# A change to a kernel

A Trainium2 kernel in raw Bass. Each change is traced through the code before it is run; then its result is given, and at the end why.

## The inputs

From the reference program:

~~~python
D_MODEL = 1024
BATCH = 1
SEQ = 256
DEPTH = 1
GLA_HEADS = 4
GLA_DK = 64
GLA_DV = 128
GLA_GATE_RANK = 16
GLA_GATE_TEMP = 16.0
GLA_CHUNK = 64
SWA_HEADS = 8
SWA_KV_HEADS = 2
SWA_HEAD_DIM = 64
SWA_WINDOW = 128
SWA_BLOCK = 128
PEER_HEADS = 8
PEER_N_KEYS = 128
PEER_N_EXPERTS = PEER_N_KEYS * PEER_N_KEYS
PEER_QUERY_DIM = 256
PEER_TOPK = 16
PEER_TOKEN_BLOCK = 128
RMS_EPS = 1e-6
GLA_QK_WIDTH = GLA_HEADS * GLA_DK
GLA_WIDTH = GLA_HEADS * GLA_DV
SWA_WIDTH = SWA_HEADS * SWA_HEAD_DIM
SWA_KV_WIDTH = SWA_KV_HEADS * SWA_HEAD_DIM
MIX_WIDTH = GLA_WIDTH + SWA_WIDTH
IN_WIDTH = 2 * GLA_QK_WIDTH + GLA_WIDTH + GLA_GATE_RANK + GLA_WIDTH + SWA_WIDTH + 2 * SWA_KV_WIDTH
DEPTH_2 = 2
N_HEADS = 8
HEAD_DIM = D_MODEL // N_HEADS
Q_LORA = 256
KV_LORA = 128
IDX_HEADS = 8
IDX_DIM = 64
IDX_TOPK_MAX = 256
N_KV_GROUPS = 2
HEADS_PER_GROUP = N_HEADS // N_KV_GROUPS
CMP_LEN = 32
CMP_STRIDE = 16
CMP_HID = 256
SLC_BLK = 64
N_SLC_MAX = 16
WIN = 512
D_FF = 4 * D_MODEL
Q_BLK = 128
def setup_inputs(seed=0):
    out = dict(first_inputs(seed))
    for name, value in second_inputs(seed + 1).items():
        if name != "x":
            out[name + "_2"] = value
    return out
def setup_inputs(seed=0):
    import zlib
    import numpy as np
    out = dict(_drawn_inputs(seed))
    spreads = {}
    factors = {'norm2_g': 3.291,
     'b_gla_alpha': 2.944,
     'gla_norm_g': 3.818,
     'swa_norm_g': 3.269,
     'g_attn_2': 2.708,
     'g_mlp_2': 15.709,
     'a_g_q_lat_2': 3.11,
     'a_g_kv_lat_2': 8.0,
     'a_g_k_idx_2': 3.164,
     'g_kv_shared_2': 200.0,
     'cmp_pos_k_2': 28.37,
     'g_final_2': 175.449,
     'cmp_pos_v_2': 64.0}
    for name, (base, spread) in spreads.items():
        noise = np.random.default_rng([zlib.crc32(name.encode()), seed]).standard_normal(out[name].shape)
        drawn = base * np.exp(spread * noise) if base else spread * noise
        out[name] = __import__('jax').numpy.asarray(drawn.astype(out[name].dtype))
    for name, factor in factors.items():
        out[name] = (out[name] * factor).astype(out[name].dtype)
    return out
~~~

## The kernel

This version passes the check below. Parts that the changes do not touch are left out, as marked.

~~~python
from contextlib import ExitStack
import concourse.bass as bass
from concourse import mybir
ALU = mybir.AluOpType
ACT = mybir.ActivationFunctionType
F32 = mybir.dt.float32
BF16 = mybir.dt.bfloat16
F32R = mybir.dt.float32r
U32 = mybir.dt.uint32
I32 = mybir.dt.int32
AX = mybir.AxisListType.X
P = 128
T = 256
TT = T // P
D = 1024
# ... lines 16 to 18 left out
RING = 4
# ... lines 20 to 24 left out
SH, SD = 8, 64
PH, NKEY, TOPK = 8, 128, 16
NH, HD = 8, 128
IH, IDIM, ITOP = 8, 64, 64
QL = 256
NB = 32
CL, CS, NCMP = 32, 16, 15
HID = 256
FF = 4096
# ... lines 34 to 40 stand in the diff
    _n += _k
NSLOT = _n
MOD = 6 * C
ARING = 4
GATED_FROM = 40
GROUPS = T // 4
_USES = [("w_in", 18), ("w_out", 8), ("peer_q", 16), ("peer_u", 128), ("a_in", 4), ("q_idx", 2), ("a_o", 8),
         ("mlp0", 32), ("kv", 12), ("b_in", 8), ("b_o", 8), ("mlp1", 32)]
USE, _n = {}, 0
# ... lines 50 to 62 stand in the diff
        _n[_sem] += _k
XSPLIT = {n: i for i, n in enumerate(["w_out", "a_o", "b_in", "b_o"])}
RAW = {n: C * i for i, n in enumerate(["mlp0", "kv", "mlp1"])}
KV_TILES = (0, 1, 2, 3, 4, 5, 8, 9, 6, 7, 10, 11)
BODY = 8
_COLS = [("b_ada", 48), ("n1", 8), ("n2", 8), ("b_alpha", 2), ("gla_g", 4), ("swa_g", 4), ("fin", 8),
         ("attn", 16), ("mlp", 16), ("q_lat", 2), ("kv_lat", 1), ("k_idx", 1), ("kv_sh", 8), ("fin2", 8),
         ("pos_k", 32), ("pos_v", 32)]
COL, _n = {}, 0
for _name, _k in _COLS:
    COL[_name] = _n
    _n += _k
NCOL = _n
NORMS = ["n1", "gla", "swa", "n2", "fin", "attn0", "lat", "mlp0", "attn1", "mlp1", "fin2"]
NORM = {n: i + 1 for i, n in enumerate(NORMS)}
SQUARED = {n: i + 1 for i, n in enumerate(n for n in NORMS if n not in ("fin", "attn0", "lat", "mlp0", "attn1", "mlp1"))}
def attention_units():
    units = [("swa", tt, j + 4 * half, 0, True, True) for tt in range(TT) for j in range(4) for half in range(2)]
    units += [("dsa", tt, h, 0, True, True) for tt in range(TT) for h in range(NH)]
    units += [("nsa", tt, h, b, b == 0, b == 1) for half in range(2) for b in range(2) for tt in range(TT)
              for h in range(half * NH // 2, (half + 1) * NH // 2)]
    return units
UNITS = attention_units()
SPAN = {k: (min(i for i, u in enumerate(UNITS) if u[0] == k), 1 + max(i for i, u in enumerate(UNITS) if u[0] == k))
        for k in ("swa", "dsa", "nsa")}
OUTNO, _outs = [], {}
for _u in UNITS:
    OUTNO.append(_outs.setdefault(_u[:3], len(_outs)))
NSA_OUT = OUTNO[SPAN["nsa"][0]]
SEMS = """c_loaded x_loaded cols_loaded small_loaded xn_ready h_scaled h_chunks h2_sq h2_sum h2_scaled h2_hi h2_lo consts_made casts_made c_silu ada_used chain_dve chain_act chain_pool slots_used evacs alr_psum
alr_copied z_psum squares sums roots normed la_parts ex_ready ex_done gla_ops kl_psum kl_copied gla_scores
gla_scores_masked state_psum states_ready intra_psum inter_psum intra_copied gla_o_ready gla_done att_inverse att_prebias chosen gates_done att_scored
att_biased att_max att_exp att_normed att_transposed att_copied att_pv att_out peer_scored peer_copied
# ... lines 96 to 105 stand in the diff
        def sb(name, shape, dt=F32, offset=None):
            size = {F32: 4, F32R: 4, BF16: 2}[dt]
            for k in shape[1:]:
                size *= k
            assert offset is not None or place["next"] + size <= nc.sbuf_usable_end
            if offset is None:
                offset = place["next"]
                place["next"] += -(-size // 64) * 64
            where[name] = offset
            return nc.alloc_sbuf_tensor_at(name, shape, dt, offset=offset)
        where = {}
        s = {n: ctx.enter_context(nc.semaphore(n)) for n in SEMS}
        slot_full = [ctx.enter_context(nc.semaphore(f"slot_full{k}")) for k in range(RING)]
        ada_first = [ctx.enter_context(nc.semaphore(f"ada_first{k}")) for k in range(C)]
        ada_full = [ctx.enter_context(nc.semaphore(f"ada_full{k}")) for k in range(ARING)]
        ring = sb("ring", [P, RING, D])
        ring_lo = sb("ring_lo", [P, RING, D], F32R, where["ring"])
        ring_hi = sb("ring_hi", [P, 2, D], F32R)
        big = sb("big", [P, NKEY, T])
        XT = sb("XT", [P, C, T])
        Xh, Xl = sb("Xh", [P, C, T], F32R), sb("Xl", [P, C, T], F32R)
        scr = sb("scr", [P, 2 * D])
        sq = sb("sq", [P, C, T])
        R = sb("R", [P, 3 * T])
        tk = sb("tk", [P, 2304])
        ones = sb("ones", [P, P])
        ident = sb("ident", [P, P])
# ... lines 133 to 139 left out
        sinks = sb("sinks", [P, SH])
        bigf = big[:, :, :].rearrange("p a b -> p (a b)")
# ... lines 142 to 164 left out
        fin_row = sb("fin_row", [P, D], F32, where["Xh"])
        scratch = sb("scratch", [P, TT, D], F32, where["Xl"])
        out_rows = sb("out_rows", [P, TT, D], F32, where["sq"])
        def area_r(name, *dims):
            n = dims[0] * dims[1]
            offset = where["big"] + 4 * at["back"]
# ... lines 171 to 210 left out
        qT, oT = area("back", NH, T), area("back", NH, T)
        small = area("back", C, 32)
        cq, ckv, ki = area("back", 2, T), area("back", T), area("back", T)
        qi, qa = area("back", 4, T), area("back", NH, T)
        ckvT = area("back", TT, P)
        wi = area("back", TT, IH)
# ... lines 217 to 223 stand in the diff
        hid = area("back", 2, 2, 2 * NCMP)
        hgelu = area("back", 2, HID)
        hx = area("back", 2, NH, 16)
# ... lines 227 to 245 left out
        def slot(n):
            return ring[:, n % RING, :]
# ... lines 248 to 293 left out
        halves = (slice(0, 512), slice(512, D))
        def split_high(act, name, k, g=None):
            n = SLOT[name] + k
            act.wait_ge(slot_full[n % RING], tick(g, BODY // RING * 16, 16 * (n // RING + 1)))
            act.wait_ge(s["slots_used"], tick(g, BODY, n - 1))
            for half in halves:
                nc.scalar.activation(ring_hi[:, n % 2, half], ring[:, n % RING, half], ACT.Copy).then_inc(s["split_hi"], 1)
        def split_low(eng, api, name, k, g=None):
            n = SLOT[name] + k
            for j, half in enumerate(halves):
                eng.wait_ge(s["split_hi"], tick(g, 2 * BODY, 2 * (SPLIT[name] + k) + j + 1))
                api.tensor_tensor(ring_lo[:, n % RING, half], ring[:, n % RING, half],
                                  ring_hi[:, n % 2, half], ALU.subtract).then_inc(s[LOW[name][0]], 1)
        block = ctx.enter_context(nc.Block())
        @block.sync
        def _(sp):
            for dst, src, sem in ((cols[:, :], cols_d, "cols_loaded"), (relb[0:NB, :], relb_d, "small_loaded"),
# ... lines 311 to 314 left out
            for k in range(RING):
                if k < 2:
                    sp.wait_ge(s["ada_used"], 8 + 4 * k)
                sp.dma_start(ring[:, k, :], weights_d[k, :, :]).then_inc(slot_full[k], 16)
            with sp.Fori(1, NSLOT // RING) as g:
                for k in range(RING):
                    sp.wait_ge(s["slots_used"], g * RING + (k + 1 - RING))
# ... lines 322 to 329 left out
        def _(pool):
# ... lines 331 to 335 left out
            for n_row in range(2 * C):
                pool.dma_start(mod_row(n_row), ada_d[n_row, :, :]).then_inc(ada_first[n_row // 2], 16)
# ... lines 338 to 363 left out
            nc.gpsimd.memset(big[:, mid_hi:NKEY, :], 1.0).then_inc(s["ones_set"], 1)
# ... lines 365 to 373 left out
            pool.wait_ge(s["slots_used"], SLOT["peer_q"])
# ... lines 375 to 384 left out
            pool.dma_start(small, small_d[:, :, 16:48]).then_inc(s["bias_loaded"], 16)
# ... lines 386 to 402 left out
            nc.gpsimd.affine_select(out=Bt, in_=Bt, compare_op=ALU.is_ge, fill=NEG, base=P,
                                    pattern=[[0, NH], [-1, T]], channel_multiplier=1).then_inc(s["bias_ready"], 1)
# ... lines 405 to 411 left out
            pool.wait_ge(s["bias_ready"], 1)
            for tt in range(TT):
# ... lines 414 to 417 left out
                nc.gpsimd.affine_select(out=score[:, tt, 0:n_key], in_=score[:, tt, 0:n_key], compare_op=ALU.is_ge,
                                        fill=NEG, base=tt * P, pattern=[[-1, n_key]],
                                        channel_multiplier=1).then_inc(s["causal_done"], 1)
            u0, u1 = SPAN["dsa"]
            for u in range(u0, u1):
                tt, h = UNITS[u][1:3]
                L = keys_of(u)
                pool.wait_ge(s["chosen"], tt + 1)
                if u >= u0 + 4:
                    pool.wait_ge(s["att_exp"], u - 3)
# ... lines 428 to 433 stand in the diff
            pool.wait_ge(s["gates_done"], 1)
            for u in range(*SPAN["nsa"]):
                _, tt, h, b = UNITS[u][:4]
# ... lines 437 to 440 left out
            add_squares("mlp1")
            pool.wait_ge(s["slots_used"], SLOT["mlp1"])
            pool.dma_start(fin_row[:, :], fin_row_d.partition_broadcast(P)).then_inc(s["weights_row_loaded"], 16)
        @block.tensor
        def _(pe):
            mm = nc.tensor.matmul
            def wait_slot(n):
                pe.wait_ge(slot_full[n % RING], 16 * (n // RING + 1))
            def project(n, e, rhs):
# ... lines 450 to 455 left out
                last.then_inc(s["slots_used"], 1)
            def project_tokens(n, e, lhs, copied=None):
# ... lines 458 to 461 left out
                for tt in range(TT):
                    for c in range(C):
                        last = mm(entry(e)[:, tt * P:(tt + 1) * P], lhs[:, c, tt * P:(tt + 1) * P],
                                  slot(n)[:, c * P:(c + 1) * P], start=(c == 0), stop=(c == C - 1))
                        if copied and c == 0 and tt == 0:
                            last.then_inc(s["slots_used"], 1)
                last.then_inc(s["slots_used"], 1)
# ... lines 469 to 473 left out
            def split_ready(name, k, half, g):
                sem, before = LOW[name]
                pe.wait_ge(s[sem], tick(g, 2 * BODY, 2 * (before + k) + half + 1))
# ... lines 477 to 480 left out
            def up_slot(name, k, e, g, per_round, x=None, xs=(Xh, Xl)):
# ... lines 482 to 489 left out
                last.then_inc(s["slots_used"], 1)
            def raw_slot(name, between):
# ... lines 492 to 499 left out
                last.then_inc(s["slots_used"], 1)
            def one_sum(name):
                pe.wait_ge(s["sum_ready"], ("mlp0", "mlp1").index(name) + 1)
# ... lines 503 to 508 left out
            def down_slot(name, k, xh, xl, g):
# ... lines 510 to 514 left out
                last.then_inc(s["slots_used"], 1)
            def token_slot(name, k, xh, xl, g):
# ... lines 517 to 525 left out
                last.then_inc(s["slots_used"], 1)
# ... lines 527 to 534 left out
            def attend(kind, query, keys, values, extra=None, between=None):
                u0, u1 = SPAN[kind]
# ... lines 537 to 550 left out
                def open_bank(w):
                    bank, half = (w - NSA_OUT) % 2, (w - NSA_OUT) // 8
                    pe.wait_ge(s["att_out"], NSA_OUT + 6 * half + (bank + 1 if half else 0))
# ... lines 554 to 672 left out
            def first_query():
# ... lines 674 to 680 left out
                last.then_inc(s["slots_used"], 1)
# ... lines 682 to 720 left out
            def open_acc():
                for b in range(2 * 4):
                    last = mm(paccf[:, b * T:(b + 1) * T], zeros[:, 0:P], zeros[:, :], start=(b % 2 == 0), stop=False,
                              skip_group_check=True)
                return last
            def close_acc():
                for b in range(2 * 4):
                    last = mm(paccf[:, b * T:(b + 1) * T], zeros[:, 0:P], zeros[:, :], start=False, stop=True,
                              skip_group_check=True)
# ... lines 730 to 739 left out
            def latent_slot(i, ready):
# ... lines 741 to 746 left out
                last.then_inc(s["slots_used"], 1)
# ... lines 748 to 770 left out
            last.then_inc(s["slots_used"], 1)
# ... lines 772 to 789 left out
            for i in range(2):
# ... lines 791 to 796 left out
                last.then_inc(s["slots_used"], 1)
# ... lines 798 to 801 left out
            last.then_inc(s["ckv_psum"], 1)
            pe.wait_ge(s["q_copied"], 1)
# ... lines 804 to 807 left out
            last.then_inc(s["slots_used"], 1)
            pe.wait_ge(s["ckv_copied"], 1)
            pe.wait_ge(s["qabs_copied"], 1)
            attend("dsa", lambda u: qa[:, UNITS[u][2], UNITS[u][1] * P:(UNITS[u][1] + 1) * P],
                   lambda u: ckv[:, 0:keys_of(u)], lambda u: (slice(0, P), [ckvT[:, k, :] for k in range(TT)]))
            pe.wait_ge(s["att_out"], OUTNO[SPAN["dsa"][1] - 1] + 1)
# ... lines 814 to 817 left out
            last.then_inc(s["slots_used"], 1)
            for i in range(C):
                up_slot("a_o", i, USE["a_o"] + i, None, 0, "a_o" if i == 0 else None)
            def down(name, k, g):
                done = 0 if name == "mlp0" else FF // P
                pe.wait_ge(s["act_tiles"], tick(g, 4, done + k // BODY * 4 + k % 4 + 1))
# ... lines 824 to 827 left out
            def residual_rows(product):
                for c in range(C):
                    pe.wait_ge(s["evacs"], USE[product] + c + 1)
                    for tt in range(TT):
                        at0 = tt * D + c * P
                        mm(paccf[:, at0:at0 + P], XT[:, c, tt * P:(tt + 1) * P], ident[:, :], start=(c % 4 == 0), stop=False,
                           skip_group_check=True)
            def last_rows(name, k):
                n = SLOT[name] + k
                for tt in range(TT):
                    rows = slice(tt * P, (tt + 1) * P)
                    xh, xl = act_h[:, k % 4, rows], act_l[:, k % 4, rows]
# ... lines 840 to 846 left out
            def mlp(name):
                if name == "mlp0":
                    open_acc()
                raw_slot(name, lambda c: None)
                one_sum(name)
                for k in range(1, 4):
                    up_slot(name, k, USE[name] + k, None, 4, None, raw_x[name])
                if name == "mlp1":
                    residual_rows("b_o")
                for k in range(4, 8):
                    down(name, k, None)
                with pe.Fori(1, FF // P // 4 - (name == "mlp1")) as g:
                    for k in range(4):
                        up_slot(name, k, USE[name] + k, g, 4, None, raw_x[name])
                    for k in range(4, 8):
                        down(name, k, g)
                if name == "mlp0":
                    close_acc()
                else:
                    k0 = 2 * FF // P - BODY
                    for k in range(k0, k0 + 4):
                        up_slot(name, k, USE[name] + k // BODY * 4 + k % 4, None, 4, None, raw_x[name])
                    for k in range(k0 + 4, k0 + 7):
                        down(name, k, None)
                    pe.wait_ge(s["act_tiles"], 2 * FF // P)
                    last_rows(name, k0 + 7)
            mlp("mlp0")
# ... lines 874 to 877 left out
            pe.wait_ge(s["hs_ready"], C)
            for i in range(4):
                project_tokens(SLOT["kv_t"] + i, USE["kv"] + 8 + i, HS, "w2_copied" if i == 0 else None)
# ... lines 881 to 885 left out
            last.then_inc(s["gate_psum"], 1)
            for kv in range(2):
                name = ("w1k", "w1v")[kv]
# ... lines 889 to 903 stand in the diff
                    for j in range(2):
                        last = nc.tensor.transpose(paccf[:, 1024 + (2 * kv + j) * 32:1024 + (2 * kv + j) * 32 + 2 * NCMP],
                                                   hgelu[0:2 * NCMP, kv, j * P:(j + 1) * P],
                                                   ident[0:2 * NCMP, 0:2 * NCMP])
                last.then_inc(s["hid_psum"], 1)
            def compressed():
                pe.wait_ge(s["hid_spread"], 1)
                for j in range(2):
                    last = mm(paccf[:, 0:2 * NCMP], w2s[:, j * P:(j + 1) * P], hid[:, 0, j, :], start=(j == 0), stop=(j == 1))
                for j in range(2):
                    last = mm(paccf[:, 512:512 + P], hx[:, j, :, :], w2s[:, T + j * P:T + (j + 1) * P],
                              start=(j == 0), stop=(j == 1))
                last.then_inc(s["w2_psum"], 1)
            def cmp_scores(h):
                pe.wait_ge(s["evacs"], USE["b_in"] + h + 1)
# ... lines 919 to 924 left out
            for i in range(C):
                up_slot("b_in", i, USE["b_in"] + i, None, 0, "b_in" if i == 0 else None)
                if i == 0:
                    hidden_turned()
                elif i == 1:
# ... lines 930 to 964 left out
        def _(act):
# ... lines 966 to 970 left out
            def f(out, in_, func, **k):
                return nc.scalar.activation(out, in_, func, **k)
# ... lines 973 to 977 left out
            def raw_high(name, c):
                col, at0 = raw_gain[name]
                f(raw_x[name][0][:, c, :], XT[:, c, :], ACT.Copy, scale=column(col, at0 + c)).then_inc(s["raw_hi"], 1)
            def raw_square(name, c):
                f(sq[:, c, :], XT[:, c, :], ACT.Square).then_inc(s["raw_sq"], 1)
            def x_high(x, j):
                f(Xh[:, 4 * j:4 * j + 4, :], x, ACT.Copy).then_inc(s["x_hi"], 1)
# ... lines 985 to 987 left out
            def evac(n_slot, dst, src, **k):
                act.wait_ge(s["slots_used"], n_slot + 1)
                f(dst, src, k.pop("func", ACT.Copy), **k).then_inc(s["evacs"], 1)
            def attend(kind, out_of, between=None):
                u0, u1 = SPAN[kind]
                Sx, Px, PTx = (Ssw, Psw, PTsw) if kind == "swa" else (Sb, Pb, PTb)
                def exps(u):
                    wid = keys_of(u) + (1 if kind == "swa" else 0)
                    act.wait_ge(s["att_max"], u + 1)
                    if u >= 4:
                        act.wait_ge(s["att_transposed"], u - 3)
                    f(Px[:, u % 4, 0:wid], Sx[:, u % 4, 0:wid], ACT.Exp, bias=stats[:, u % 4:u % 4 + 1],
                      accum_out=stats[:, 4 + u % 4:5 + u % 4]).then_inc(s["att_exp"], 1)
                def copies(u):
                    act.wait_ge(s["att_transposed"], u + 1)
                    if kind == "nsa" and u == u0 + 4:
                        act.wait_ge(s["cmp_t"], 1)
                        f(pcT, paccf[:, 1280:1536].rearrange("p (a b) -> p a b", a=TT), ACT.Copy).then_inc(s["cmp_t_copied"], 1)
                    if u >= 2:
                        act.wait_ge(s["att_pv"], u - 1)
                    f(PTx[:, u % 2, 0:keys_of(u)], turned_psum(u)[:, 0:keys_of(u)],
                      ACT.Copy).then_inc(s["att_copied"], 1)
                def outs(u):
                    if UNITS[u][5]:
                        rows, dst = out_of(u)
                        w = OUTNO[u]
                        act.wait_ge(s["att_pv"], u + 1)
# ... lines 1015 to 1026 stand in the diff
            act.dma_start(XT[:, :, :], xT_d).then_inc(s["x_loaded"], 16)
            act.wait_ge(s["casts_made"], 1)
            act.wait_ge(s["c_loaded"], 16)
            f(cs, cs, ACT.Silu).then_inc(s["c_silu"], 1)
# ... lines 1031 to 1033 left out
            for h in range(NH):
                act.wait_ge(s["row_psum"], h + 1)
                f(brow[:, h, :], row_bank(h)[:, 0:BROW], ACT.Copy).then_inc(s["row_copied"], 1)
# ... lines 1037 to 1042 left out
            f(alr[0:16, :], pm[0:16, 0:T], ACT.Copy).then_inc(s["alr_copied"], 1)
# ... lines 1044 to 1078 left out
            f(klT, paccf[:, 512:1024].rearrange("p (a b c) -> p a b c", a=HP, b=TT), ACT.Copy).then_inc(s["kl_copied"], 1)
# ... lines 1080 to 1134 left out
            def expert_tile(k, g=None):
                act.wait_ge(s["slots_used"], tick(g, BODY, SLOT["peer_u"] + k + 1))
                dst = big[:, k, :] if g is None else big[:, bass.ds(g * BODY + k, 1), :]
                f(dst, entry(USE["peer_u"] + k), ACT.Gelu).then_inc(s["evacs"], 1)
            def gated_tile(k, place, g=None):
                act.wait_ge(s["slots_used"], tick(g, BODY, SLOT["peer_u"] + k + 1))
                act.wait_ge(s["weighted"], tick(g, BODY, k - GATED_FROM + 1))
                f(place, entry(USE["peer_u"] + k), ACT.Gelu).then_inc(s["evacs"], 1)
            def value_slice(k, g=None):
                src = big[:, k, :] if g is None else big[:, bass.ds(g * BODY + k, 1), :]
                f(vh[:, k % 2, :], src, ACT.Copy).then_inc(s["slice_hi"], 1)
# ... lines 1146 to 1180 left out
            f(scr[:, 0:D], paccf[:, 0:D], ACT.Copy).then_inc(s["acc_copied"], 1)
# ... lines 1182 to 1186 left out
            def latent_square(i):
                act.wait_ge(s["slots_used"], SLOT["a_in"] + i + 1)
# ... lines 1189 to 1197 left out
            f(wi, pm[:, 0:TT * IH].rearrange("p (a b) -> p a b", a=TT), ACT.Copy,
              scale=float(IH) ** -0.5 * float(IDIM) ** -0.5).then_inc(s["widx_copied"], 1)
            for i in range(TT * IH):
# ... lines 1201 to 1204 left out
                f(rel[:, i % 4, 0:(tt + 1) * P], score_psum(i)[:, 0:(tt + 1) * P], ACT.Relu).then_inc(s["rel_relu"], 1)
            for i in range(2):
                act.wait_ge(s["slots_used"], SLOT["uq"] + i + 1)
                last = f(qT[:, 4 * i:4 * i + 4, :], pacc[:, 4 * i:4 * i + 4, :], ACT.Copy)
            last.then_inc(s["q_copied"], 1)
            act.wait_ge(s["ckv_psum"], 1)
# ... lines 1211 to 1221 stand in the diff
                    raw_high(name, i)
                    raw_square(name, i)
                    if i + 2 < C:
                        split_high(act, product, i + 2)
                    else:
                        split_high(act, name, i + 2 - C)
            def mlp(name, x_no, tiles):
                root(NORM[name])
                def hidden_tile(k, g=None):
                    j, done = k % 4, (k // BODY) * 4 + k % 4
                    act.wait_ge(s["evacs"], tick(g, 4, USE[name] + done + 1))
                    f(act_t[:, j, :], relu_t[:, j, :], ACT.Square)
                    f(act_h[:, j, :], relu_t[:, j, :], ACT.Square).then_inc(s["act_hi"], 1)
                with act.Fori(0, FF // P // 4 - 1) as g:
                    for k in range(BODY):
                        split_high(act, name, k + 2, g)
                        if k < 4:
                            hidden_tile(k, g)
                for k in range(2 * FF // P - BODY, 2 * FF // P):
                    if k + 2 < 2 * FF // P:
                        split_high(act, name, k + 2)
                    if k % BODY < 4:
                        hidden_tile(k)
            after_product("a_o", "mlp0")
            mlp("mlp0", 4, 0)
            split_high(act, "kv", 0)
# ... lines 1248 to 1251 left out
            split_high(act, "kv", 1)
            root(NORM["attn1"])
            for i in range(2, 8):
                split_high(act, "kv", i)
            for kv in range(2):
                act.wait_ge(s["windows_ready"], 2 * kv + 2)
                f(xk_h[:, kv, :, :], xk[:, kv, :, :], ACT.Copy).then_inc(s["xk_hi"], 1)
# ... lines 1259 to 1276 stand in the diff
            split_high(act, "b_in", 0)
            split_high(act, "b_in", 1)
            hidden(1)
            for i in range(C):
                if i + 2 < C:
                    split_high(act, "b_in", i + 2)
                evac(SLOT["b_in"] + i, qT[:, i, :], entry(USE["b_in"] + i), scale=float(HD) ** -0.5)
                if i == 0:
                    act.wait_ge(s["hid_psum"], 1)
                    f(hid.rearrange("p a b c -> p (a b) c"),
                      paccf[:, 1024:1024 + P].rearrange("p (a c) -> p a c", c=32)[:, :, 0:2 * NCMP], ACT.Copy)\
                        .then_inc(s["hid_copied"], 1)
                elif i == 1:
                    act.wait_ge(s["w2_psum"], 1)
# ... lines 1291 to 1299 stand in the diff
                elif i == 21:
                    act.wait_ge(s["att_out"], NSA_OUT + NH)
                    x_high(oT[:, 0:4, :], 0)
            attend("nsa", lambda u: (slice(0, P), oT[:, UNITS[u][2], UNITS[u][1] * P:(UNITS[u][1] + 1) * P]), nsa_between)
            act.wait_ge(s["att_out"], OUTNO[SPAN["nsa"][1] - 1] + 1)
            x_high(oT[:, 4:8, :], 1)
            after_product("b_o", "mlp1")
            mlp("mlp1", 6, 32)
            act.wait_ge(s["roots"], NORM["mlp1"])
# ... lines 1309 to 1316 left out
        def _(dve):
# ... lines 1318 to 1323 left out
            def x_low(name, x, j):
                dve.wait_ge(s["x_hi"], 2 * XSPLIT[name] + j + 1)
                v.tensor_tensor(Xl[:, 4 * j:4 * j + 4, :], x, Xh[:, 4 * j:4 * j + 4, :], ALU.subtract)\
# ... lines 1327 to 1336 left out
            def attend(kind, bias, filler=None):
                u0, u1 = SPAN[kind]
                Sx, Px = (Ssw, Psw) if kind == "swa" else (Sb, Pb)
                def logits(u):
                    L = keys_of(u)
                    dve.wait_ge(s["att_scored"], u + 1)
                    if u >= 4:
                        dve.wait_ge(s["att_exp"], u - 3)
                    bias(u, Sx[:, u % 4, 0:L], score_psum(u)[:, 0:L])
                    dve.wait_ge(s["att_biased"], u + 1)
                    wid = L + (1 if kind == "swa" else 0)
                    v.reduce_max(stats[:, u % 4:u % 4 + 1], Sx[:, u % 4, 0:wid], AX, negate=True)\
                        .then_inc(s["att_max"], 1)
                def normed(u):
                    dve.wait_ge(s["att_exp"], u + 1)
                    inverse = v.reciprocal(stats[:, 8 + u % 4:9 + u % 4], stats[:, 4 + u % 4:5 + u % 4])
                    if kind == "nsa":
                        inverse.then_inc(s["att_inverse"], 1)
                        return
                    step(inverse)
                    pr = Px[:, u % 4, 0:keys_of(u)]
                    v.tensor_scalar(pr, pr, stats[:, 8 + u % 4:9 + u % 4], None, ALU.mult).then_inc(s["att_normed"], 1)
                for st in range(u0, u1 + 1):
                    if st < u1:
                        logits(st)
                    if u0 <= st - 1:
                        normed(st - 1)
                    if filler is not None:
                        filler(st - u0)
# ... lines 1366 to 1483 left out
            def raw_low(name, c):
                col, at0 = raw_gain[name]
                dve.wait_ge(s["raw_hi"], RAW[name] + c + 1)
                v.scalar_tensor_tensor(raw_x[name][1][:, c, :], XT[:, c, :], column(col, at0 + c), raw_x[name][0][:, c, :],
                                       ALU.mult, ALU.subtract).then_inc(s["raw_lo"], 1)
            def raw_residual(product, name):
                for i in range(C):
                    e = USE[product] + i
                    dve.wait_ge(s["slots_used"], SLOT[product] + i + 1)
# ... lines 1493 to 1506 left out
            def residual(name, gate=None):
                for i in range(C):
# ... lines 1509 to 1511 left out
                    dve.wait_ge(s["slots_used"], SLOT[name] + i + 1)
# ... lines 1513 to 1526 left out
            for i in range(C):
# ... lines 1528 to 1530 left out
                dve.wait_ge(s["slots_used"], SLOT["w_out"] + i + 1)
# ... lines 1532 to 1563 left out
            for i in range(2 * PH):
                h, half = i // 2, i % 2
# ... lines 1566 to 1598 left out
            v.tensor_tensor(g3, g3, strided(mx[:, 0:1], [[1, 16], [0, 16]]), ALU.subtract).then_inc(s["gate_logits"], 1)
# ... lines 1600 to 1627 left out
            def slice_low(k, g=None):
                dve.wait_ge(s["slice_hi"], tick(g, BODY, k + 1))
                src = big[:, k, :] if g is None else big[:, bass.ds(g * BODY + k, 1), :].rearrange("p a b -> p (a b)")
                v.tensor_tensor(vl[:, k % 2, :], src, vh[:, k % 2, :], ALU.subtract).then_inc(s["slice_lo"], 1)
# ... lines 1632 to 1715 left out
            dve.wait_ge(s["slots_used"], SLOT["q_idx"] + 1)
# ... lines 1717 to 1719 left out
            v.tensor_tensor(cq, cq, strided(lat[:, 0:1], [[0, 2], [1, T]]), ALU.mult).then_inc(s["q_in"], 1)
# ... lines 1721 to 1723 left out
            for i in range(TT * IH):
# ... lines 1725 to 1727 left out
                if i % IH:
                    dve.wait_ge(s["rel_added"], i)
                    v.scalar_tensor_tensor(score[:, tt, 0:L], rel[:, i % 4, 0:L], wi[:, tt, h:h + 1], score[:, tt, 0:L],
                                           ALU.mult, ALU.add).then_inc(s["rel_added"], 1)
                else:
                    v.tensor_scalar(score[:, tt, 0:L], rel[:, i % 4, 0:L], wi[:, tt, h:h + 1], None, ALU.mult)\
                        .then_inc(s["rel_added"], 1)
            dve.wait_ge(s["causal_done"], TT)
            for r in range(ITOP // 8):
                for tt in range(TT):
                    L = (tt + 1) * P
                    src = score if r == 0 else work
                    last = v.max(top8[:, tt, :], src[:, tt, 0:L])
                step(last)
                for tt in range(TT):
                    L = (tt + 1) * P
                    src = score if r == 0 else work
                    last = v.match_replace(work[:, tt, 0:L], top8[:, tt, :], src[:, tt, 0:L], -3.0e38)
                step(last)
            dve.wait_ge(s["x_ready"], 2)
            for tt in range(TT):
                L = (tt + 1) * P
                v.tensor_scalar(selb[:, tt, 0:L], work[:, tt, 0:L], -2.0e38, NEG, ALU.is_gt, ALU.mult)\
                    .then_inc(s["chosen"], 1)
            def dsa_bias(u, S, ps):
                tt, h = UNITS[u][1:3]
# ... lines 1754 to 1765 stand in the diff
                v.tensor_copy(stats[:, 0:1], stats[:, 0:1]).then_inc(s["normed"], 1)
                def relu(k, g=None):
                    j, done = k % 4, (k // BODY) * 4 + k % 4
                    dve.wait_ge(s["slots_used"], tick(g, BODY, SLOT[name] + k + 1))
                    v.scalar_tensor_tensor(relu_t[:, j, :], entry(USE[name] + j), 0.0, R[:, 0:T], ALU.max, ALU.mult)\
                        .then_inc(s["evacs"], 1)
                def hidden_low(k, g=None):
                    done = (k // BODY) * 4 + k % 4 + (0 if name == "mlp0" else FF // P)
                    dve.wait_ge(s["act_hi"], tick(g, 4, done + 1))
                    v.tensor_tensor(act_l[:, k % 4, :], act_t[:, k % 4, :], act_h[:, k % 4, :], ALU.subtract)\
                        .then_inc(s["act_tiles"], 1)
                n_slots = 2 * FF // P
                with dve.Fori(0, n_slots // BODY - 1) as g:
                    for j in range(BODY):
                        split_low(dve, v, name, j + 2, g)
# ... lines 1781 to 1784 left out
                for j in range(n_slots - BODY, n_slots):
                    if j + 2 < n_slots:
                        split_low(dve, v, name, j + 2)
# ... lines 1788 to 1801 left out
            def window(i):
# ... lines 1803 to 1806 left out
                v.tensor_tensor(xk[:, kv, :, g * NCMP:(g + 1) * NCMP], src, ps, ALU.add).then_inc(s["windows_ready"], 1)
            def kv_out(i):
                dve.wait_ge(s["slots_used"], SLOT["kv"] + i + 1 + (i >= 8))
                if i < 8:
                    v.tensor_tensor(KV[:, KV_TILES[i], :], entry(USE["kv"] + i), R[:, 0:T], ALU.mult).then_inc(s["evacs"], 1)
                else:
                    v.tensor_copy(KV[:, KV_TILES[i], :], entry(USE["kv"] + i)).then_inc(s["evacs"], 1)
            for i in range(8):
                if i + 2 < 8:
                    split_low(dve, v, "kv", i + 2)
                kv_out(i)
                v.scalar_tensor_tensor(HS[:, i, :], XT[:, i, :], column("kv_sh", i), R[:, 0:T], ALU.mult, ALU.mult)\
                    .then_inc(s["hs_ready"], 1)
# ... lines 1820 to 1826 left out
            last.then_inc(s["normed"], 1)
            kv_out(9)
            for kv in range(2):
# ... lines 1830 to 1849 stand in the diff
                split_low(dve, v, "b_in", i)
                if i == 2:
                    dve.wait_ge(s["hid_copied"], 1)
# ... lines 1853 to 1857 left out
                elif i == 3:
                    dve.wait_ge(s["w2_psum"], 1)
# ... lines 1860 to 1865 left out
            def cmp_shift():
# ... lines 1867 to 1871 left out
                v.tensor_tensor(cS[:, :, 0:NCMP], cS[:, :, 0:NCMP], strided(cst[:, 0, 0:1], [[1, TT * NH], [0, NCMP]]),
                                ALU.subtract).then_inc(s["cmp_shifted"], 1)
# ... lines 1874 to 1884 left out
            def nsa_bias(u, S, ps):
                L = keys_of(u)
                v.tensor_tensor(S, ps, Bt[:, UNITS[u][2], T - L:T], ALU.add).then_inc(s["att_biased"], 1)
            def nsa_filler(i):
                if i == 0:
# ... lines 1890 to 1899 stand in the diff
            mlp_out("mlp1", 3)
            def rows_out(tt):
                dve.wait_ge(s["row_roots"], tt + 1)
                step(v.reciprocal(stats[:, 8 + tt:9 + tt], stats[:, 4 + tt:5 + tt]))
                for half in halves:
                    v.scalar_tensor_tensor(out_rows[:, tt, half], paccf[:, tt * D + half.start:tt * D + half.stop],
                                           stats[:, 8 + tt:9 + tt], fin_row[:, half], ALU.mult, ALU.mult)\
# ... lines 1907 to 1910 left out
def kernel(**inputs):
# ... lines 1912 to 1915 left out
    def tiles(w):
        return w.reshape(C, P, -1, P).transpose(2, 1, 0, 3).reshape(-1, P, D)
# ... lines 1918 to 1929 left out
    a_tiles = tiles(np.concatenate([a_in[:, :384], kidx, kidx], axis=1))
    def rows2(w):
        return w.reshape(2, P, -1, 512).transpose(2, 1, 0, 3).reshape(-1, P, D)
    def mlp(l):
        up = tiles(a["w_up_2"][l]).reshape(-1, 4, P, D)
        down = a["w_down_2"][l].reshape(-1, 4, P, D)
        return np.concatenate([up, down], axis=1).reshape(-1, P, D)
    def w1(w):
        return w.reshape(8, 4, P, HID).transpose(0, 2, 1, 3).reshape(8, P, D)
    w2 = np.concatenate([w.reshape(2, P, P).transpose(1, 0, 2).reshape(P, 256)
                         for w in (a["cmp_w2_k_2"], a["cmp_w2_v_2"])] + [np.zeros((P, 512), np.float32)], axis=1)[None]
    b_in = a["b_w_in_2"][0]
    kv_tiles = tiles(a["w_kv_shared_2"])[list(KV_TILES)]
    weights = np.concatenate([
        tiles(np.concatenate([qg, kg, rg, qs, ks, vg, vs], axis=1)), tiles(w_out),
# ... lines 1945 to 1951 stand in the diff
        return x.reshape(-1, P).T
    by_chunk = [i for c in range(C) for i in (C + c, c)] + list(range(2 * C, MOD))
    k_idx_g = a["a_g_k_idx_2"][0]
    columns = np.concatenate([
# ... lines 1956 to 1958 left out
        cols(np.concatenate([k_idx_g, k_idx_g])), cols(a["g_kv_shared_2"]), cols(a["g_final_2"]),
# ... lines 1960 to 1964 left out
    bucket = np.where(dist < exact, dist, np.minimum(large, NB - 1))
    onehot = (bucket[None, :] == np.arange(NB)[:, None]).astype(np.float32)
    arrays = {
        "xT": a["x"][0].reshape(T, C, P).transpose(2, 1, 0),
# ... lines 1969 to 1975 stand in the diff
    args = [nc.dram_tensor(k, x.shape, mybir.dt.from_np(x.dtype), kind="ExternalInput").ap() for k, x in arrays.items()]
    args.append(nc.dram_tensor("outT", (P, C * T), F32, kind="ExternalOutput").ap())
    build(nc, *args)
    r = run_bass_kernel_spmd(nc, [arrays], core_ids=[0])
    return r.results[0]["outT"].reshape(P, TT, D).transpose(1, 0, 2).reshape(1, T, D)
~~~

## The check

Each version is built for the chip and then run in the instruction-level simulator with its race detector on. The run must end, and the outputs must be finite and agree with the reference within bounds. A version can fail by a data race, a semaphore race, a deadlock, NaN or inf, wrong values, a read of memory that it has not written, or a refusal by the build. The simulator fills memory that was never written with NaN and refuses most reads of bytes that still belong to an earlier tile.

## Change 1, to the kernel above

~~~diff
--- before.py
+++ after.py
@@ -34,7 +34,7 @@
 BROW = 384
 _COUNTS = [("w_in", 18), ("w_out", 8), ("peer_q", 16), ("peer_u", 128),
            ("peer_v", 128), ("a_in", 4), ("q_idx", 1), ("uq", 2), ("uk", 1), ("uv", 1), ("a_o", 8), ("mlp0", 64),
-           ("kv", 8), ("w2", 1), ("kv_t", 4), ("w1k", 8), ("w1v", 8), ("b_in", 8), ("b_o", 8), ("mlp1", 64)]
+           ("kv", 8), ("w2", 1), ("kv_t", 4), ("w1v", 8), ("b_in", 8), ("b_o", 8), ("mlp1", 64)]
 SLOT, _n = {}, 0
 for _name, _k in _COUNTS:
     SLOT[_name] = _n
@@ -50,13 +50,14 @@
 for _name, _k in _USES:
     USE[_name] = _n
     _n += _k
+_SPLITS = [x for name, k in _COUNTS for x in ([("w1k", 8)] if name == "w1v" else []) + [(name, k)]]
 SPLIT, _n = {}, 0
-for _name, _k in _COUNTS:
+for _name, _k in _SPLITS:
     if _name in ("w_out", "peer_q", "peer_u", "peer_v", "a_o", "mlp0", "kv", "w1k", "w1v", "b_in", "b_o", "mlp1"):
         SPLIT[_name] = _n
         _n += _k
 LOW, _n = {}, {"split_lo": 0, "split_lo_pool": 0}
-for _name, _k in _COUNTS:
+for _name, _k in _SPLITS:
     if _name in SPLIT:
         _sem = "split_lo_pool" if _name in ("peer_q", "peer_u") else "split_lo"
         LOW[_name] = (_sem, _n[_sem])
@@ -96,10 +97,10 @@
 peer_read split_hi split_lo split_lo_pool x_hi x_split raw_hi raw_lo raw_sq sum_ready x_chunks slice_hi slice_lo act_hi gate_logits gates_exp lists_ready
 lists_psum lists_copied ones_set onehots products combined weighted acc_copied turned acc_done x_ready fin_x fin_sq fin_in hs_in lat_sq lat_scaled q_in ckv_in widx_psum
 widx_copied rel_psum rel_relu rel_added causal_done relb_spread row_psum row_copied row_stored bias_loaded
-bias_ready q_copied qabs_copied ckv_psum ckv_copied act_tiles hs_ready windows_ready xk_hi xk_lo w2_copied w2_psum hid_gelu hid_psum
+bias_ready q_copied qabs_copied ckv_psum ckv_copied act_tiles hs_ready windows_ready w1_full w1_used xk_hi xk_lo w2_copied w2_psum hid_gelu hid_psum
 hid_copied hid_spread kc_copied vc_ready gate_psum gate_exp cmp_psum cmp_shifted cmp_exp cmp_ready cmp_t
 cmp_t_copied weights_row_loaded rows_done row_squares row_roots out_ready out_stored""".split()
-def build(nc, xT_d, c_d, cols_d, ada_d, weights_d, small_d, alpha_d, keys_d, relb_d, onehot_d, sinks_d, fin_row_d, out_d):
+def build(nc, xT_d, c_d, cols_d, ada_d, weights_d, small_d, alpha_d, keys_d, relb_d, onehot_d, sinks_d, fin_row_d, w1k_d, out_d):
     ctx = ExitStack()
     with ctx:
         place = {"next": -(-nc.sbuf_base // 64) * 64}
@@ -217,7 +218,11 @@
         rel = area("back", 4, T)
         score, work, selb = area("back", TT, T), area("back", TT, T), area("back", TT, T)
         top8 = area("back", TT, 8)
-        w2s, spare = rel[:, 0:2, :].rearrange("p a b -> p (a b)"), top8[:, 0, :]
+        w2s, spare = selb.rearrange("p a b -> p (a b)"), top8[:, 0, :]
+        at_w1 = [(x.offset - bigf[:, 0:1].offset) for x in
+                 (qa[:, 0:4, 0:T], qa[:, 4:8, 0:T], oT[:, 0:4, 0:T], oT[:, 4:8, 0:T], qi, rel, score, cq)]
+        w1_raw = [bigf[:, x:x + D] for x in at_w1]
+        w1_lo = [sb(f"w1_lo{k}", [P, D], F32R, where["big"] + 4 * x) for k, x in enumerate(at_w1)]
         KV = area("back", 12, T)
         HS = area("back", C, T)
         xk = area("back", 2, CL, 2 * NCMP)
@@ -428,6 +433,9 @@
                 nc.gpsimd.tensor_tensor(Sb[:, u % 4, 0:L], Bt[:, h, T - L:T], selb[:, tt, 0:L], ALU.add)\
                     .then_inc(s["att_prebias"], 1)
             add_squares("mlp0")
+            pool.wait_ge(s["slots_used"], SLOT["a_o"])
+            for k in range(8):
+                pool.dma_start(w1_raw[k], w1k_d[k, :, :]).then_inc(s["w1_full"], 16)
             n_w2 = SLOT["w2"]
             pool.wait_ge(slot_full[n_w2 % RING], 16 * (n_w2 // RING + 1))
             nc.gpsimd.tensor_copy(w2s, ring[:, n_w2 % RING, 0:512]).then_inc(s["w2_copied"], 1)
@@ -889,15 +897,16 @@
                 out = (pm, pn)[kv][0:2 * NCMP, 0:HID]
                 pe.wait_ge(s["xk_lo"], kv + 1)
                 for i in range(8):
-                    n = SLOT[name] + i
+                    n = SLOT["w1v"] + i
+                    high, low = ring_hi[:, n % 2, :], (ring_lo[:, n % RING, :] if kv else w1_lo[i][:, :])
                     for l in range(4):
                         if l % 2 == 0:
                             split_ready(name, i, l // 2, None)
                         xh, xl, w = xk_h[:, kv, 4 * i + l, :], xk_l[:, kv, 4 * i + l, :], slice(l * HID, (l + 1) * HID)
-                        mm(out, xh, ring_hi[:, n % 2, w], start=(i == 0 and l == 0), stop=False, skip_group_check=True)
-                        mm(out, xh, ring_lo[:, n % RING, w], start=False, stop=False, skip_group_check=True)
-                        last = mm(out, xl, ring_hi[:, n % 2, w], start=False, stop=(i == 7 and l == 3), skip_group_check=True)
-                    last.then_inc(s["slots_used"], 1)
+                        mm(out, xh, high[:, w], start=(i == 0 and l == 0), stop=False, skip_group_check=True)
+                        mm(out, xh, low[:, w], start=False, stop=False, skip_group_check=True)
+                        last = mm(out, xl, high[:, w], start=False, stop=(i == 7 and l == 3), skip_group_check=True)
+                    last.then_inc(s["slots_used" if kv else "w1_used"], 1)
             def hidden_turned():
                 pe.wait_ge(s["hid_gelu"], 2)
                 for kv in range(2):
@@ -1015,12 +1024,12 @@
                         f(dst, out_psum(w, rows), ACT.Copy)\
                             .then_inc(s["att_out"], 1)
                 for st in range(u0, u1 + 5):
-                    if st < u1:
-                        exps(st)
                     if u0 <= st - 3 < u1:
                         copies(st - 3)
                     if u0 <= st - 5 < u1:
                         outs(st - 5)
+                    if st < u1:
+                        exps(st)
                     if between:
                         between(st - u0)
             act.dma_start(cs, c_d.partition_broadcast(P)).then_inc(s["c_loaded"], 16)
@@ -1211,11 +1220,12 @@
             f(ckvT, pn[:, 0:T].rearrange("p (a b) -> p a b", a=TT), ACT.Copy).then_inc(s["ckv_copied"], 1)
             act.wait_ge(s["slots_used"], SLOT["uk"] + 1)
             f(qa, pacc[:, :, :], ACT.Copy, scale=float(HD) ** -0.5).then_inc(s["qabs_copied"], 1)
-            split_high(act, "a_o", 0)
-            attend("dsa", lambda u: (slice(0, P), oT[:, UNITS[u][2], UNITS[u][1] * P:(UNITS[u][1] + 1) * P]))
+            def dsa_between(i):
+                if i == 10 or i == 12:
+                    split_high(act, "a_o", i // 2 - 5)
+            attend("dsa", lambda u: (slice(0, P), oT[:, UNITS[u][2], UNITS[u][1] * P:(UNITS[u][1] + 1) * P]), dsa_between)
             act.wait_ge(s["slots_used"], SLOT["uv"] + 1)
             both_high(pacc)
-            split_high(act, "a_o", 1)
             def after_product(product, name):
                 for i in range(C):
                     act.wait_ge(s["evacs"], USE[product] + i + 1)
@@ -1259,18 +1269,25 @@
             act.wait_ge(s["slots_used"], SLOT["kv"] + 8)
             act.wait_ge(s["normed"], NORM["attn1"])
             both_high(HTb)
-            split_high(act, "w1k", 0)
-            split_high(act, "w1k", 1)
+            def w1k_high(i):
+                act.wait_ge(s["w1_full"], 16 * 8)
+                if i >= 2:
+                    act.wait_ge(s["w1_used"], i - 1)
+                for half in halves:
+                    f(ring_hi[:, (SLOT["w1v"] + i) % 2, half], w1_raw[i][:, half], ACT.Copy).then_inc(s["split_hi"], 1)
+            w1k_high(0)
+            w1k_high(1)
             act.wait_ge(s["gate_psum"], 1)
             f(gates, paccf[:, 1536:1536 + TT * 24].rearrange("p (a b) -> p a b", a=TT), ACT.Exp, scale=-1.0)\
                 .then_inc(s["gate_exp"], 1)
             def hidden(kv):
-                act.wait_ge(s["slots_used"], SLOT[("w1k", "w1v")[kv]] + 8)
+                act.wait_ge(s[("w1_used", "slots_used")[kv]], (8, SLOT["w1v"] + 8)[kv])
                 f(hgelu[0:2 * NCMP, kv, :], (pm, pn)[kv][0:2 * NCMP, 0:HID], ACT.Gelu_apprx_tanh).then_inc(s["hid_gelu"], 1)
             for i in range(2, 8):
-                split_high(act, "w1k", i)
-            split_high(act, "w1v", 0)
-            split_high(act, "w1v", 1)
+                w1k_high(i)
+            for i in range(2):
+                act.wait_ge(s["w1_used"], 7 + i)
+                split_high(act, "w1v", i)
             hidden(0)
             for i in range(2, 8):
                 split_high(act, "w1v", i)
@@ -1291,9 +1308,9 @@
                     f(kc, paccf[:, 0:2 * NCMP], ACT.Copy).then_inc(s["kc_copied"], 1)
                 elif i == 2:
                     f(spare[:, 0:1], eps[:, 0:1], ACT.Exp)
-            split_high(act, "b_o", 0)
-            split_high(act, "b_o", 1)
             def nsa_between(i):
+                if i == 10 or i == 12:
+                    split_high(act, "b_o", i // 2 - 5)
                 if i == 1:
                     act.wait_ge(s["cmp_shifted"], 1)
                     f(cP, cS, ACT.Exp).then_inc(s["cmp_exp"], 1)
@@ -1754,12 +1771,13 @@
                 L = keys_of(u)
                 dve.wait_ge(s["att_prebias"], u - SPAN["dsa"][0] + 1)
                 v.tensor_tensor(S, ps, S, ALU.add).then_inc(s["att_biased"], 1)
-            split_low(dve, v, "a_o", 0)
-            attend("dsa", dsa_bias)
+            def dsa_filler(i):
+                if i == 12 or i == 14:
+                    split_low(dve, v, "a_o", i // 2 - 6)
+            attend("dsa", dsa_bias, filler=dsa_filler)
             dve.wait_ge(s["x_ready"], 3)
             v.tensor_copy(stats[:, 0:1], stats[:, 0:1]).then_inc(s["normed"], 2)
             both_low("a_o", pacc)
-            split_low(dve, v, "a_o", 1)
             raw_residual("a_o", "mlp0")
             def mlp_out(name, k):
                 inverse_root(NORM[name])
@@ -1830,20 +1848,25 @@
                 dve.wait_ge(s["xk_hi"], kv + 1)
                 v.tensor_tensor(xk_l[:, kv, :, :], xk[:, kv, :, :], xk_h[:, kv, :, :], ALU.subtract).then_inc(s["xk_lo"], 1)
             kv_out(10)
-            split_low(dve, v, "w1k", 0)
-            split_low(dve, v, "w1k", 1)
+            def w1k_low(i):
+                for j, half in enumerate(halves):
+                    dve.wait_ge(s["split_hi"], 2 * (SPLIT["w1k"] + i) + j + 1)
+                    v.tensor_tensor(w1_lo[i][:, half], w1_raw[i][:, half], ring_hi[:, (SLOT["w1v"] + i) % 2, half], ALU.subtract)\
+                        .then_inc(s["split_lo"], 1)
+            w1k_low(0)
+            w1k_low(1)
             kv_out(11)
-            split_low(dve, v, "w1k", 2)
+            w1k_low(2)
             dve.wait_ge(s["gate_exp"], 1)
             step(v.tensor_scalar(gates, gates, 1.0, None, ALU.add))
             v.reciprocal(gates, gates).then_inc(s["gates_done"], 1)
-            split_low(dve, v, "w1k", 3)
+            w1k_low(3)
             both_low("b_in", HTb)
             dve.wait_ge(s["bias_ready"], 1)
             v.tensor_scalar(cbias, cmask, 1.0, -NEG, ALU.subtract, ALU.mult)
             v.memset(cS, 0.0)
             for i in range(4, 8):
-                split_low(dve, v, "w1k", i)
+                w1k_low(i)
             for i in range(8):
                 split_low(dve, v, "w1v", i)
             for i in range(C):
@@ -1890,10 +1913,10 @@
                     cmp_shift()
                 elif i == 2:
                     cmp_weights()
+                elif i == 12 or i == 14:
+                    split_low(dve, v, "b_o", i // 2 - 6)
                 elif i == 23:
                     x_low("b_o", oT[:, 0:4, :], 0)
-            split_low(dve, v, "b_o", 0)
-            split_low(dve, v, "b_o", 1)
             attend("nsa", nsa_bias, filler=nsa_filler)
             x_low("b_o", oT[:, 4:8, :], 1)
             raw_residual("b_o", "mlp1")
@@ -1945,7 +1968,7 @@
         tiles(a["w_peer_q"][0]), u, v, a_tiles, rows2(a["a_w_q_idx_2"][0].reshape(QL, -1)),
         rows2(a["a_w_uq_2"][0].reshape(QL, -1)), a["a_w_uk_2"][0].transpose(2, 1, 0).reshape(1, P, D),
         a["a_w_uv_2"][0].reshape(1, P, D), tiles(a["a_w_o_2"][0]), mlp(0), kv_tiles[:8], w2, kv_tiles[8:],
-        w1(a["cmp_w1_k_2"]), w1(a["cmp_w1_v_2"]), tiles(b_in[:, :D]), tiles(a["b_w_o_2"][0]), mlp(1)])
+        w1(a["cmp_w1_v_2"]), tiles(b_in[:, :D]), tiles(a["b_w_o_2"][0]), mlp(1)])
     assert weights.shape == (NSLOT, P, D)
     small = np.concatenate([alr, a_in[:, 448:456], b_in[:, D:]], axis=1).reshape(C, P, 48).transpose(1, 0, 2)
     def cols(x):
@@ -1969,7 +1992,7 @@
         "c": a["c"][0], "cols": columns, "ada": a["w_ada"][0].T.reshape(MOD, P, D)[by_chunk],
         "weights": weights, "small": small, "w_alpha": a["w_gla_alpha"][0],
         "keys": np.concatenate([a["peer_keys_1"][0].T, a["peer_keys_2"][0].T], axis=1),
-        "rel_bias": a["rel_bias_2"], "bucket_onehot": onehot, "sinks": a["swa_sinks"][0], "fin_row": a["g_final_2"],
+        "rel_bias": a["rel_bias_2"], "bucket_onehot": onehot, "sinks": a["swa_sinks"][0], "fin_row": a["g_final_2"], "w1k": w1(a["cmp_w1_k_2"]),
     }
     arrays = {"in_" + k: np.ascontiguousarray(x) for k, x in arrays.items()}
     nc = bacc.Bacc("TRN2", target_bir_lowering=False, num_devices=1)
~~~

### Trace

1. The diff, hunk by hunk.
 - `_COUNTS` loses `("w1k", 8)`. `_SPLITS` puts it back for `SPLIT` and `LOW` only.
 - Semaphores `w1_full` and `w1_used` and argument `w1k_d` are added.
 - `w2s` moves from `rel` to `selb`. `at_w1`, `w1_raw` and `w1_lo` lay eight 1024-element blocks over `qa`, `oT`, `qi`, `rel`, `score` and `cq` inside `big`.
 - Pool waits for `slots_used` at `SLOT["a_o"]`, then starts eight DMAs on `w1_full`.
 - The PE hidden matmuls take `w1_lo` for kv = 0 and increment `w1_used`.
 - ACT `attend` puts `exps` after `copies` and `outs`.
 - ACT `split_high(act, "a_o", 0/1)` moves into `dsa_between` at i = 10 and 12.
 - ACT `w1k_high` and new `w1_used` waits replace the old w1k splits. The `b_o` splits move into `nsa_between` at 10 and 12.
 - DVE `split_low` for `a_o` moves to fillers 12 and 14, w1k gets `w1k_low`, and `b_o` moves to fillers 12 and 14.
 - Host side: w1k leaves `weights` and becomes the last input.

2. Slot numbers. The running sums give w_in 0, w_out 18, peer_q 26, peer_u 42, peer_v 170, a_in 298, q_idx 302, uq 303, uk 305, uv 306, a_o 307, mlp0 315, kv 379, w2 387, kv_t 388, w1v 392, b_in 400, b_o 408, mlp1 416, and NSLOT = 480. 480 / 4 = 120, so `Fori(1, NSLOT // RING)` covers every slot. The host concatenation drops the same 8 tiles. `w1k_d` is the last input parameter and "w1k" the last array. This closes.

3. Split counters. Does `SPLIT` follow the issue order? `_SPLITS` holds kv, w1k, w1v, b_in, b_o, and ACT issues the halves in that order. DVE is the only writer of `split_lo` over the same stretch. Two increments per tile match `2 * (SPLIT + i) + j + 1`. This closes.

4. The w1 blocks. `qa` halves, `oT` halves, `qi` and `rel` are 4 * 256 = 1024 elements each. `score` is 512, and `work`, allocated next, is 512, so that block ends where `selb` begins. `cq` 512 + `ckv` 256 + `ki` 256 = 1024, ending at `qi`. This takes `area` to go upward, as the `area_r` offset suggests. The last PE readers of `qa`, `ckv` and `oT` lie at or before the uv matmuls, whose increment brings `slots_used` to 307. That is the Pool wait. `work` is read by the `chosen` instructions, which Pool waited for at `tt + 1` = 2. Other names that may alias these areas stand in left-out lines, so that stays open.

5. `w2s` over `selb`. Pool's own `att_prebias` adds read `selb`, and DVE wrote it before `chosen`. `add_squares("mlp0")`, whose waits are left out, stands between them and the copy. No conflict shows.

6. `ring_hi` in w1k. `w1k_high(0)` writes buffer 392 % 2 = 0, last used by kv slot 386. `act.wait_ge(s["slots_used"], SLOT["kv"] + 8)` = 387 covers it. i = 2 waits `w1_used` 1, which is tile 0 done. i = 7 waits 6, which is tile 5 done. w1v 0 waits 7 (tile 6, buffer 0) and w1v 1 waits 8 (tile 7, buffer 1). `w1_full` is awaited at 128, the full total of eight DMAs, so no partial count is trusted. The in-place low write follows `split_hi`, which follows the ACT read. This closes.

7. ACT reordering in `attend`. Can `copies(st - 3)` need `exps(st)`? It needs the transpose of unit st-3, which needs `att_normed` for that unit. In swa and dsa DVE reaches that after `logits(st - 2)` and needs `att_exp` only for st-3, already issued; in nsa it gives `att_inverse` there. `outs(st - 5)` needs the pv of st-5, fed by `copies(st - 5)` two steps back. A cycle would need PE to place work that depends on `exps(st)`, such as the transpose of unit st itself, ahead of these. PE's step order is left out, and nothing printed shows such a cycle.

8. `split_high(act, "a_o", 0)` at i = 10. n = 307. It waits on `slot_full[3]` and on `slots_used` at n - 1 = 306. Before `attend("dsa", ...)` PE has incremented for uk (slot 305), giving 306. The slot's DMA needs slot 303 used, which also holds. This passes.

9. `split_high(act, "a_o", 1)` at i = 12. n = 308, and the printed line is `act.wait_ge(s["slots_used"], tick(g, BODY, n - 1))`, so with g = None the target is 307. Who produces 307? Slot 306 is uv. In PE the order is `attend("dsa", ...)`, then `pe.wait_ge(s["att_out"], OUTNO[SPAN["dsa"][1] - 1] + 1)`, then the left-out lines ending in `last.then_inc(s["slots_used"], 1)`. So 307 comes only after the last dsa output has been copied.

10. Can `att_out` reach that value while ACT waits? The dsa span is TT * NH = 16 units. ACT runs st - u0 from 0 to 20. By the end of step 12's work it has issued `exps` 0..12, `copies` 0..9 and `outs` 0..7. `between(12)` then blocks. Outputs 8..15 are produced only by ACT's own later `outs` calls, in steps 13 to 20. `att_out` therefore stays 8 short, PE cannot start uv, and `slots_used` stays at 306.

11. Could another increment supply the missing one? `slots_used` carries one count per slot. The ring reload waits `g * RING + (k + 1 - RING)` and the waits `SLOT[name] + i + 1` depend on that exact count. The earlier code placed this split after `act.wait_ge(s["slots_used"], SLOT["uv"] + 1)`, the same value 307, beyond the dsa loop. Slot 306 does not itself use `ring_hi`, yet the generic wait on n-2 still applies and `split_high` is unchanged. ScalarE's queue is strict FIFO by the Trainium skill's PSUM page, so no later ACT work can pass the blocked instruction. The suspicion stands: ACT waits for PE's uv, and PE waits for ACT's outputs.

12. The same move for `b_o`. n = 408 waits 407 and n = 409 waits 408. All eight b_in slots (400..407) are used before nsa, giving 408, so both pass. DVE filler 12 for `a_o` 0 needs only split_hi of a_o 0. Filler 14 needs a_o 1 and would hang behind ACT.

13. Weighing. The cycle in steps 9 and 10 is met on every schedule, during the dsa attention, before any w1k DMA starts. The unseen aliases of step 4 lie later and cannot be met first. The forecast is a deadlock at `dsa_between(12)`.

Verdict before the run: it deadlocks (chance of passing: 3 in 100).

### Result

The version deadlocked.

~~~text
DeadlockException: Deadlock detected!
simulate(): machine quiescent with 12 timeline(s) still parked — deadlock:
  Core 0: PE waits for ACT, ACT waits for PE.
  The program has branches, so an instruction said to be still to come may never run.
  Core 0: PE is stuck at I-3283 (EventSemaphore, just before kernel.py:580): att_copied (Sem153) is 26 and must be >= 27. ACT I-7235 (Activation, kernel.py:981) would add 1, but comes 3 instructions after I-7231, where ACT is stuck; 37 more instructions would add to it.
  Core 0: ACT is stuck at I-7231 (Activation, kernel.py:305): slots_used (Sem119) is 306 and must be >= 307. PE I-3333 (Matmult, kernel.py:825) would add 1, but comes 39 instructions after I-3283, where PE is stuck; 84 more instructions would add to it.
  Core 0: SP is stuck at I-11241 (FusedRegOps, just before kernel.py:327): slots_used (Sem11
~~~

## Trying a fix

Steps 9 to 11 name this cycle: ACT's stop at slots_used 306 of 307 is `a_o` tile 1; PE's att_copied 26 is 16 swa plus ten dsa copies. Its ACT and DVE calls must follow uv; a smaller count would rest on unseen uses of ring_hi.

~~~diff
--- before.py
+++ after.py
@@ -1222,9 +1222,10 @@
             f(qa, pacc[:, :, :], ACT.Copy, scale=float(HD) ** -0.5).then_inc(s["qabs_copied"], 1)
             def dsa_between(i):
-                if i == 10 or i == 12:
-                    split_high(act, "a_o", i // 2 - 5)
+                if i == 10:
+                    split_high(act, "a_o", 0)
             attend("dsa", lambda u: (slice(0, P), oT[:, UNITS[u][2], UNITS[u][1] * P:(UNITS[u][1] + 1) * P]), dsa_between)
             act.wait_ge(s["slots_used"], SLOT["uv"] + 1)
             both_high(pacc)
+            split_high(act, "a_o", 1)
             def after_product(product, name):
                 for i in range(C):
@@ -1773,10 +1774,11 @@
                 v.tensor_tensor(S, ps, S, ALU.add).then_inc(s["att_biased"], 1)
             def dsa_filler(i):
-                if i == 12 or i == 14:
-                    split_low(dve, v, "a_o", i // 2 - 6)
+                if i == 12:
+                    split_low(dve, v, "a_o", 0)
             attend("dsa", dsa_bias, filler=dsa_filler)
             dve.wait_ge(s["x_ready"], 3)
             v.tensor_copy(stats[:, 0:1], stats[:, 0:1]).then_inc(s["normed"], 2)
             both_low("a_o", pacc)
+            split_low(dve, v, "a_o", 1)
             raw_residual("a_o", "mlp0")
             def mlp_out(name, k):
~~~

ACT can now finish the dsa outputs, so PE can run uv and bring 307. Tile 0 needs only 306, and the split counters keep their order on both engines. For b_o, tiles 0 and 1 need 407 and 408, both reached before nsa. The remaining risk is what the deadlock hid: the w1k blocks over areas whose other uses are left out, and the new place of w2s. Chance of passing: 82 in 100.

The patched version passed the check.

The run confirms that the four edits together remove the deadlock and that no fault behind it shows in the simulator; the patched version was not run on a chip. The patch cures the fault. It gives up the overlap of `a_o` tile 1's split with the dsa attention; tile 0's stays inside. The DVE edits were not tested alone. The `b_o` splits need no mend, since b_in already brings 408.

## Why change 1 failed

A semaphore wait can be met only if the increment it needs does not itself depend on later work of the waiting engine. The rule comes from the code's own order. Before the change, ACT split `a_o` tile 1 only after the loop, behind its wait for `SLOT["uv"] + 1`. That wait asks for the same count, so the helper's wait was already met. The Trainium skill's PSUM page calls the ScalarE queue strict FIFO, so a chip would hang too (not run).

The trace in hindsight. The forecast of the trace was right. Step 9 decided it with the target 307, and step 10 counted how far ACT gets.

Step 11 is false in "PE waits for ACT's outputs". PE is parked earlier, inside the dsa attention, on the copy of dsa unit 10; it has not reached the `att_out` wait.

Steps 4, 5 and 7 rested on left-out lines: aliases, the waits of `add_squares`, PE's step order. The patched version keeps those parts, so the check finds no fault in them in the simulator. It also keeps the `b_o` splits at 10 and 12, which step 12 had found to pass. Step 12 is inexact in that DVE would hang at filler 14: DVE cannot reach that call. `normed` of dsa unit 13 stands before it in the same step of DVE's loop and needs `exps` of unit 13, which ACT issues only in its step 13. The call now stands after `both_low("a_o", pacc)`.

To carry over. When a prefetch or split moves into a loop that several engines advance together, work out the semaphore value its helper waits for and check that the increment reaching it does not depend on a later step of the waiting engine, as it does here, where it stands after that loop on the other engine. Do so for each tile index, since here tile 0 fitted and tile 1 did not.
